# A change to a kernel

A Trainium2 kernel in raw Bass. Each change is traced through the code before it is run; then its result is given, and at the end why.

## The inputs

From the reference program:

~~~python
D_MODEL = 1024
BATCH = 1
SEQ = 128
DEPTH = 1
DEC_BATCH = 1
DEC_SEQ = 512
PAST_LEN = 128
GRID_W = 64
N_HEADS = 6
HEAD_DIM = 64
V_DIM = 2 * HEAD_DIM
ATTN_QK_WIDTH = N_HEADS * 2 * HEAD_DIM
ATTN_V_WIDTH = N_HEADS * V_DIM
N_FOURIER_GROUPS = 4
FOURIER_GROUP_DIM = 64
FOURIER_WIDTH = N_FOURIER_GROUPS * FOURIER_GROUP_DIM
IN_WIDTH = 2 * ATTN_QK_WIDTH + ATTN_V_WIDTH + FOURIER_WIDTH + 2 * D_MODEL
N_EXPERTS = 16
CAPACITY_FACTOR = 2
D_FF = 2816
ROPE_THETA = 10000.0
Q_BLOCK = 128
EPS = 1e-6
SUBLN_EPS = 1e-5
N_MOD = 6
kernel_name = 'hybrid_diffusion_diffattn_fnet_ec'
_drawn_inputs = setup_inputs
def setup_inputs(seed: int = 0) -> dict:
    key = jax.random.key(seed)
    ks = jax.random.split(key, 32)
    f32 = jnp.float32
    nrm = lambda k, shape, s: jax.random.normal(k, shape, f32) * s
    return {
        'x_prompt': nrm(ks[0], (BATCH, SEQ, D_MODEL), 1.0),
        'x_sample': nrm(ks[1], (DEC_BATCH, DEC_SEQ, D_MODEL), 1.0),
        'c': nrm(ks[2], (DEC_BATCH, D_MODEL), 1.0),
        'cache_k': nrm(ks[3], (DEC_BATCH, DEPTH, N_HEADS, PAST_LEN, 2 * HEAD_DIM), 1.0),
        'cache_v': nrm(ks[4], (DEC_BATCH, DEPTH, N_HEADS, PAST_LEN, V_DIM), 1.0),
        'c_ctx': nrm(ks[5], (D_MODEL,), 1.0),
        'w_mod': nrm(ks[6], (DEPTH, D_MODEL, N_MOD * D_MODEL), 0.5 * D_MODEL ** -0.5),
        'b_mod': nrm(ks[7], (DEPTH, N_MOD * D_MODEL), 0.02),
        'g_pre_mix': 1.0 + nrm(ks[8], (DEPTH, D_MODEL), 0.02),
        'g_post_mix': 1.0 + nrm(ks[9], (DEPTH, D_MODEL), 0.02),
        'g_pre_ffn': 1.0 + nrm(ks[10], (DEPTH, D_MODEL), 0.02),
        'g_post_ffn': 1.0 + nrm(ks[11], (DEPTH, D_MODEL), 0.02),
        'w_in': nrm(ks[12], (DEPTH, D_MODEL, IN_WIDTH), D_MODEL ** -0.5),
        'lam_q1': nrm(ks[13], (DEPTH, HEAD_DIM), 0.1),
        'lam_k1': nrm(ks[14], (DEPTH, HEAD_DIM), 0.1),
        'lam_q2': nrm(ks[15], (DEPTH, HEAD_DIM), 0.1),
        'lam_k2': nrm(ks[16], (DEPTH, HEAD_DIM), 0.1),
        'g_subln': 1.0 + nrm(ks[17], (DEPTH, V_DIM), 0.02),
        'w_proj_attn': nrm(ks[18], (DEPTH, ATTN_V_WIDTH, D_MODEL), ATTN_V_WIDTH ** -0.5),
        'w_proj_fourier': nrm(ks[19], (DEPTH, FOURIER_WIDTH, D_MODEL), FOURIER_WIDTH ** -0.5),
        'w_out': nrm(ks[20], (DEPTH, D_MODEL, D_MODEL), D_MODEL ** -0.5),
        'w_router': nrm(ks[21], (DEPTH, D_MODEL, N_EXPERTS), D_MODEL ** -0.5),
        'w_gate': nrm(ks[22], (DEPTH, N_EXPERTS, D_MODEL, D_FF), D_MODEL ** -0.5),
        'w_up': nrm(ks[23], (DEPTH, N_EXPERTS, D_MODEL, D_FF), D_MODEL ** -0.5),
        'w_down': nrm(ks[24], (DEPTH, N_EXPERTS, D_FF, D_MODEL), D_FF ** -0.5),
    }
def setup_inputs(seed=0):
    import zlib
    import numpy as np
    out = dict(_drawn_inputs(seed))
    spreads = {}
    factors = {'g_post_ffn': 8.0, 'lam_k1': 2.902, 'lam_k2': 2.874, 'g_subln': 3.295}
    for name, (base, spread) in spreads.items():
        noise = np.random.default_rng([zlib.crc32(name.encode()), seed]).standard_normal(out[name].shape)
        drawn = base * np.exp(spread * noise) if base else spread * noise
        out[name] = __import__('jax').numpy.asarray(drawn.astype(out[name].dtype))
    for name, factor in factors.items():
        out[name] = (out[name] * factor).astype(out[name].dtype)
    return out
~~~

## The kernel

This version passes the check below. Parts that the changes do not touch are left out, as marked.

~~~python
from contextlib import ExitStack
import math
import numpy as np
import concourse.bass as bass
from concourse import mybir
F32 = mybir.dt.float32
F32R = mybir.dt.float32r
U32 = mybir.dt.uint32
I32 = mybir.dt.int32
ALU = mybir.AluOpType
ACT = mybir.ActivationFunctionType
AXX = mybir.AxisListType.X
P = 128
D = 1024
KD = D // P
LAT = 512
CTX = 128
TOK = LAT + CTX
NT = TOK // P
NL = LAT // P
H = 6
DH = 64
QKV = H * 2 * DH
# ... lines 24 to 36 left out
NMB = NMOD * D // 512
# ... lines 38 to 44 left out
NITEM = H * NT
NG = H + 2
# ... lines 47 to 81 left out
    both = np.stack([np.asarray(w_gate)[0], np.asarray(w_up)[0]])
    both = both.reshape(2, E_, 2, KD // 2, P, NS, 256).transpose(1, 5, 2, 4, 3, 0, 6)
# ... lines 84 to 95 left out
def program(nc, a, o):
# ... lines 97 to 99 left out
    with ExitStack() as ctx:
        def at(name, off, shape, dt=F32):
            return nc.alloc_sbuf_tensor_at(name, shape, dt, offset=SB0 + off)
        def sem(name):
            return ctx.enter_context(nc.semaphore(name))
        ps = ctx.enter_context(nc.psum_tensor("ps", [P, 8, 512], F32))
        xn_dram = nc.dram_tensor("xn_dram", [TOK, D], F32)
        ysum_dram = nc.dram_tensor("ysum_dram", [TOK, D], F32)
        gu_ring = at("gu_ring", 0, [P, GUR, 2, 1024])
        D0 = GUR * 8192
        d_ring = [at(f"d_ring{i}", D0 + i * 4096, [P, D]) for i in range(DR)]
        RING = D0 + DR * 4096
        x1 = at("x1", RING, [P, NT, D])
        E0 = RING + NT * D * 4
        zero = at("zero", 98304, [P, D])
        qT = at("qT", 0, [P, H, TOK])
        kT = at("kT", 15360, [P, H, KEYS])
        vr = at("vr", 33792, [P, 6, QKV])
        xn = at("xn", 52224, [P, NT, D])
        oT = at("oT", 52224, [P, H, TOK])
        fmT = at("fmT", 67584, [P, 2, TOK])
        hT = at("hT", 72704, [P, KD, TOK])
        mrow1 = [at(f"mrow1_{i}", 46080 + i * 2048, [P, 512]) for i in range(2)]
        mrow2 = [at(f"mrow2_{i}", 52224 + i * 2048, [P, 512]) for i in range(2)]
        fT = at("fT", 93184, [P, 2, TOK])
        Gs = at("Gs", 98304, [P, NT, 2, 256])
        dftl = at("dftl", 108544, [P, NL, 2, LAT])
        dftc = at("dftc", 124928, [P, 2, CTX])
        chan = at("chan", 125952, [P, 256])
        w_pa = at("w_pa", 93184, [P, H, D])
        rope = at("rope", 126976, [P, NL, 2, DH])
        zr = [at(f"zr{i}", 129024 + i * 1536, [P, HALF]) for i in range(3)]
        zt = at("zt", 133632, [P, HALF])
        gw = [at(f"gw{i}", E0 + i * 9216, [P, 18, P]) for i in range(2)]
        aT = at("aT", E0 + 18432, [P, 5, LAT])
        t_f = at("t_f", E0 + 28672, [P, TOK])
        t_a = at("t_a", RING, [P, KD, TOK])
        o_sb, o_sq = at("o_sb", 117760, [P, LAT]), at("o_sq", 119808, [P, LAT])
# ... lines 138 to 144 stand in the diff
        fout = at("fout", 20480, [P, NT, D])
        ggrow2 = at("ggrow2", 40960, [P, 2, D])
        slab = [at(f"slab{i}", E0 + i * 16384, [P, KD, 512]) for i in range(3)]
        slab_x, slab_y = at("slab_x", 0, [P, KD, 512]), at("slab_y", 56320, [P, KD, 512])
        lamv = at("lamv", E0 + 49152, [P, 4 * DH])
        sil_w = at("sil_w", E0 + 50176, [P, KD, 32])
# ... lines 151 to 156 stand in the diff
        rs = at("rs", 126464, [P, 2 * NITEM])
        nl = at("nl", 126720, [P, NITEM])
        xe = at("xe", E0, [CT, D])
        yr = at("yr", E0 + 4096, [CT, D])
        xeT = at("xeT", E0 + 8192, [P, KD, CT])
        sil = at("sil", E0 + 10752, [CT, 256])
        hid = at("hid", E0 + 11776, [CT, 256])
        x_hi = at("x_hi", E0 + 14848, [P, KD, CT], F32R)
        x_lo = at("x_lo", E0 + 17408, [P, KD, CT], F32R)
        h_hi = [at(f"h_hi{i}", E0 + 19968 + 640 * i, [P, 2, CT], F32R) for i in range(3)]
        h_lo = [at(f"h_lo{i}", E0 + 12800 + 640 * i, [P, 2, CT], F32R) for i in range(3)]
        w_hi = at("w_hi", E0 + 22528, [P, WB, 2, 512], F32R)
        w_lo = at("w_lo", E0 + 22528 + WB * 4096, [P, WB, 2, 512], F32R)
        work = at("work", E0 + 47104, [E_, LAT])
        topv = at("topv", E0 + 49152, [E_, CT])
        topi = at("topi", E0 + 49472, [E_, CT], U32)
        topf = at("topf", E0 + 49792, [E_, CT])
        S0 = [E0 + 53248]
# ... lines 175 to 179 left out
        ident, pT = par[:, 0:P], par[:, P:P + 97]
# ... lines 181 to 183 left out
        GG1, GG2 = small("GG1", [P, 2, KD]), small("GG2", [P, 2, KD])
# ... lines 185 to 199 left out
        ld_par, ld_lam, ld_tab, ld_cache, ld_dft, ld_wr, ld_wp, ld_wo = (
            sem(n) for n in ("ld_par", "ld_lam", "ld_tab", "ld_cache", "ld_dft", "ld_wr", "ld_wp", "ld_wo"))
# ... lines 202 to 207 left out
        x_sq, xn_ready = sem("x_sq"), sem("xn_ready")
        lam_sum, lam_exp, lam_ready = sem("lam_sum"), sem("lam_exp"), sem("lam_ready")
        zero_set = sem("zero_set")
        xT_lat, xT_ctx = sem("xT_lat"), sem("xT_ctx")
        sil_zero, mrow_done, mrow_ready, mod_summed = (sem(n) for n in ("sil_zero", "mrow_done", "mrow_ready", "mod_summed"))
        mod_done, mod1_ready, mod2_ready = sem("mod_done"), sem("mod1_ready"), sem("mod2_ready")
        h_even, h_odd = sem("h_even"), sem("h_odd")
        z_done, z_act, z_dve = sem("z_done"), sem("z_act"), sem("z_dve")
        t_done, t_ev = sem("t_done"), sem("t_ev")
        nk_stored, nv_stored = sem("nk_stored"), sem("nv_stored")
        g_done, g_ev, fm_done, fm_ev = sem("g_done"), sem("g_ev"), sem("fm_done"), sem("fm_ev")
        s_done, negm_ready, p_ready, a_ready = sem("s_done"), sem("negm_ready"), sem("p_ready"), sem("a_ready")
        aT_done, aT_ev, pv_done, o_taken, ss_done, ss_taken, o_rstd, rT_done, oT_ev = (
            sem(n) for n in ("aT_done", "aT_ev", "pv_done", "o_taken", "ss_done", "ss_taken", "o_rstd", "rT_done", "oT_ev"))
# ... lines 222 to 227 stand in the diff
            sem(n) for n in ("h2_a", "h2_v", "lg_done", "lneg_ready", "lexp_ready", "aff_ready", "affT_done", "affT_used"))
        x2_stored = [sem(f"x2_stored{i}") for i in range(2)]
        top_ready, topT_done, idx_ready = sem("top_ready"), sem("topT_done"), sem("idx_ready")
        w_hi_ready, w_lo_ready, w_used = sem("w_hi_ready"), sem("w_lo_ready"), sem("w_used")
        x_hi_ready = sem("x_hi_ready")
        hT_hi_ready, hT_lo_ready = sem("hT_hi_ready"), sem("hT_lo_ready")
        mixer_gone, router_gone = sem("mixer_gone"), sem("router_gone")
        gu_ld = [sem(f"gu_ld{i}") for i in range(GUR)]
        d_ld = [sem(f"d_ld{i}") for i in range(DR)]
        idxg_set, idxs_set, gathered, scattered = (
            sem(n) for n in ("idxg_set", "idxs_set", "gathered", "scattered"))
        pool_turn = sem("pool_turn")
        xeT_done, xeT_ev, sil_ready, hid_ready, hidT_done, yr_ready = (
            sem(n) for n in ("xeT_done", "xeT_ev", "sil_ready", "hid_ready", "hidT_done", "yr_ready"))
# ... lines 242 to 246 left out
        v_chain = sem("v_chain")
# ... lines 248 to 283 left out
        GROUPS += [[(h, t, t) for t in range(NL)] for h in range(H)]
        items = [x for group in GROUPS for x in group]
        group_end = [sum(len(x) for x in GROUPS[:g + 1]) - 1 for g in range(NG)]
# ... lines 287 to 295 left out
        def pieces(i, part):
            n = first_piece[i] + sum(share[i][:part])
            return range(n, n + share[i][part])
        def groups_done(i, part):
            return [3 * PIECES[n][0] + PIECES[n][1] for n in pieces(i, part) if PIECES[n][2] == (9, 9, 2)[PIECES[n][1]]]
# ... lines 301 to 364 left out
        def _(sp):
# ... lines 366 to 404 left out
            for m in range(KD):
                if m < 2:
                    sp.wait_ge(z_done, len(UNITS))
                else:
                    sp.wait_ge(gate_done, 3 * (m - 1))
                if m == 2:
                    sp.dma_start(w_pa[:, :, :], a["w_proj_attn"][0].rearrange("(h p) n -> p h n", p=P)).then_inc(ld_wp, 16)
                sp.dma_start(gw[m % 2][:, :, :].rearrange("p k n -> p (k n)"), a["w_gates"][m]).then_inc(ld_gw[m % 2], 16)
            sp.wait_ge(gate_done, 3 * KD)
            sp.wait_ge(pf_ev, KD)
            sp.wait_ge(oT_ev, NG)
            sp.dma_start(wo_sb[:, :, :], w_out.rearrange("(k p) n -> p k n", p=P)).then_inc(ld_wo, 16)
            for t, m in ((NL, 1), (0, 3), (1, 4), (2, 6), (3, 7)):
                sp.wait_ge(mg_ev, m + 1)
                src = a["x_prompt"][0] if t == NL else a["x_sample"][0, t * P:(t + 1) * P]
                sp.dma_start(x1[:, home(t), :], src).then_inc(ld_x[t], 16)
            def gu_load(e, j):
                if j >= GUR:
                    sp.wait_ge(w_lo_ready, unit_no(e, place["gu", (j - GUR) // 2, 2 * ((j - GUR) % 2) + 1]) + 1)
                elif is_first(e):
                    sp.wait_ge(mixer_gone, 1)
# ... lines 426 to 430 left out
            def d_load(e, j):
                if j >= DR:
                    sp.wait_ge(w_lo_ready, unit_no(e, place["d", (j - DR) // 2, (j - DR) % 2]) + 1)
                elif is_first(e):
                    sp.wait_ge(router_gone if j >= 5 else mixer_gone, 1)
# ... lines 436 to 439 left out
                    sp.wait_ge(w_lo_ready, unit_no((e[0], e[1] - 1), place["d", b // 2, b % 2]) + 1)
                src = w_down[bass.ds(number(e), 1), j * P:(j + 1) * P, :].rearrange("o p n -> p (o n)")
                sp.dma_start(d_ring[j % DR][:, :], src).then_inc(d_ld[j % DR], 16)
            def load_expert(e):
                for s in range(NS):
                    gu_load(e, 2 * s)
                    gu_load(e, 2 * s + 1)
                    if s == 1 and not is_first(e):
                        d_load((e[0], e[1] - 1), 2 * NS - 2)
                        d_load((e[0], e[1] - 1), 2 * NS - 1)
                    if s >= 2:
                        d_load(e, 2 * s - 4)
                        d_load(e, 2 * s - 3)
                d_load(e, 2 * NS - 4)
# ... lines 454 to 459 stand in the diff
            d_load((0, E_ - 1), 2 * NS - 2)
            d_load((0, E_ - 1), 2 * NS - 1)
            sp.wait_ge(scattered, 16 * (NT + E_))
            for t in range(NT):
                sp.dma_start(fin[:, t, :], ysum_dram[t * P:(t + 1) * P, :]).then_inc(ld_fin[t], 16)
            for t in range(NT):
                sp.wait_ge(f_ready, t + 1)
                dst = y_prompt[0] if t == NL else y_sample[0, t * P:(t + 1) * P]
                sp.dma_start(dst, fout[:, t, :]).then_inc(out_stored, 16)
            sp.wait_ge(out_stored, 16 * NT)
            sp.wait_ge(nk_stored, 32)
            sp.wait_ge(nv_stored, 16)
        @block.gpsimd
        def _(pool):
            steps = [0]
            def link(ins):
                steps[0] += 1
                ins.then_inc(p_chain, 1)
                pool.wait_ge(p_chain, steps[0])
            def rstd(out, ss, n, eps):
                link(pool.tensor_scalar(out, ss, 1.0 / n, eps, ALU.mult, ALU.add))
# ... lines 481 to 486 left out
            for i, t in enumerate(TILES):
                pool.wait_ge(x_sq, i + 1)
                rstd(rsx[:, t:t + 1], ssx[:, t:t + 1], D, EPS).then_inc(x_rs, 1)
# ... lines 490 to 498 left out
            pool.dma_start(new_v[0, 0].rearrange("h s d -> s h d"),
                           vr[:, 5, :].rearrange("p (h d) -> p h d", h=H)).then_inc(nv_stored, 16)
            for g in range(NG):
                pool.wait_ge(ss_taken, g + 1)
                n = len(GROUPS[g])
                pool.tensor_tensor(o_rs[:, g, 0:n], o_rs[:, g, 0:n], mhalf[:, :].to_broadcast([P, n]),
                                   ALU.pow).then_inc(o_rstd, 1)
            for i, t in enumerate(LATE):
                pool.wait_ge(y_sq, i + 1)
                rstd(rsy[:, i:i + 1], ssy[:, i:i + 1], D, EPS).then_inc(y_rs, 1)
                pool.wait_ge(x1_sq, i + 1)
                rstd(rs2[:, i:i + 1], ss2[:, i:i + 1], D, EPS).then_inc(x1_rs, 1)
# ... lines 511 to 515 left out
            pool.sem_inc(router_gone, 1)
# ... lines 517 to 519 left out
            def scatter():
                pool.indirect_dma_start(ysum_dram[:, :], bass.IndirectOffsetOnAxis(ap=idx_s[:, :], axis=0),
                                        yr[:, :], None, compute_op=ALU.add).then_inc(scattered, 16)
# ... lines 523 to 529 left out
            with pool.Fori(0, E_ - 2) as e:
                pool.wait_ge(xeT_done, e + 2)
                pool.sem_inc(pool_turn, 1)
                pool.tensor_copy(idx_g[:, :], idxT[:, bass.ds(e + 2, 1)]).then_inc(idxg_set, 1)
                pool.wait_ge(idxg_set, e + 3)
                pool.sem_inc(pool_turn, 1)
                gather()
                pool.wait_ge(scattered, (e + NT) * 16)
                pool.sem_inc(pool_turn, 1)
                pool.tensor_copy(idx_s[:, :], idxT[:, bass.ds(e, 1)]).then_inc(idxs_set, 1)
                pool.wait_ge(idxs_set, e + 1)
                pool.sem_inc(pool_turn, 1)
                pool.wait_ge(yr_ready, e + 2)
                pool.sem_inc(pool_turn, 1)
# ... lines 544 to 551 left out
            for t in range(NT):
                pool.wait_ge(f_sq, t + 1)
                rstd(rsx[:, t:t + 1], ssx[:, t:t + 1], D, EPS).then_inc(f_rs, 1)
        @block.tensor
        def _(pe):
            def mm(out, lhsT, rhs, first, last, **kw):
                return pe.matmul(out, lhsT, rhs, start=first, stop=last, **kw)
            def x_lat(k):
                for t in range(NL):
                    last = pe.transpose(ps[:, k % 4, t * P:(t + 1) * P], xn[:, t, k * P:(k + 1) * P], ident)
# ... lines 562 to 565 left out
            def mod_rows(i):
# ... lines 567 to 571 left out
                for k0 in range(0, KD, 4):
                    for j in range(4):
                        last = mm(ps[32 * j:32 * j + 32, 6 + i % 2, :], sil_w[:, k0 + j, :], slab_of("mod", i)[:, k0 + j, :],
                                  k0 == 0, k0 > 0)
                last.then_inc(mrow_done, 1)
            def mod_T(i):
# ... lines 578 to 581 left out
                for m in range(4):
                    last = pe.transpose(ps[:, (4 if i < N_M1 else 6) + i % 2, m * P:(m + 1) * P],
                                        mrow[:, m * P:(m + 1) * P], ident)
# ... lines 585 to 592 left out
            for k in range(KD):
                last = pe.transpose(ps[:, 4 + k // 4, (k % 4) * P:(k % 4 + 1) * P], xn[:, NL, k * P:(k + 1) * P],
                                    ident)
# ... lines 596 to 598 left out
            def f_part(c, k, c0, c1):
                return mm(ps[:, bank(c if c0 == 0 else 2 + c), 0:c1 - c0], slab_of("in", 0)[:, k, c * P:(c + 1) * P],
# ... lines 601 to 618 left out
            for c in range(2):
                for k in range(KD):
                    last = f_part(c, k, LAT, TOK)
                last.then_inc(z_done, 1)
            def transposes(j):
# ... lines 624 to 630 left out
                for h in range(3):
                    last = pe.transpose(b[:, h * P:(h + 1) * P], src[:, h * P:(h + 1) * P], ident)
                last.then_inc(t_done, 1)
            for u, (kind, n, half, t) in enumerate(UNITS):
# ... lines 635 to 640 left out
                for k in range(KD):
                    last = mm(ps[:, bank(u), 0:HALF], hT[:, k, t * P:(t + 1) * P], slab_of("in", n)[:, k, 0:HALF],
# ... lines 643 to 657 left out
            for t in range(NT):
                for c in range(2):
                    if g >= 3:
                        pe.wait_ge(g_ev, g - 2)
                    mm(ps[:, 4 + g % 3, 0:256], fT[:, c, t * P:(t + 1) * P], chan[:, :], True, True).then_inc(g_done, 1)
# ... lines 663 to 665 left out
            for c in range(2):
                for i in range(2 * NL):
                    t, part = divmod(i, 2)
                    last = mm(ps[:, c, :], Gs[:, t, c, part * P:(part + 1) * P], dftl[:, t, part, :], i == 0,
                              i == 2 * NL - 1)
                last.then_inc(fm_done, 1)
            for c in range(2):
                for part in range(2):
                    last = mm(ps[:, 2 + c, 0:CTX], Gs[:, NL, c, part * P:(part + 1) * P], dftc[:, part, :], part == 0,
                              part == 1)
# ... lines 676 to 680 left out
            def scores(i):
# ... lines 682 to 685 left out
                for x0 in range(k0, k1, 512):
                    x1_ = min(x0 + 512, k1)
                    for c in range(2):
                        last = mm(ps[:, 2 * c + (x0 - k0) // 512, 0:x1_ - x0],
# ... lines 690 to 692 left out
            def turn(i, part):
                if part == 0:
                    pe.wait_ge(a_ready, i + 1)
                if parts_before(i) + part >= 1:
                    pe.wait_ge(aT_ev, parts_before(i) + part)
                blocks = [0] if parts_of(i) == 1 else [(0, 1, 2), (3, 4)][part]
                for n, j in enumerate(blocks):
                    last = pe.transpose(ps[:, 4, n * P:(n + 1) * P], pr[2 * (i % 2) + 1][:, j * P:(j + 1) * P], ident)
                last.then_inc(aT_done, 1)
            def values(g):
                pe.wait_ge(aT_ev, parts_before(group_end[g] + 1))
                h, t, _ = GROUPS[g][0]
                if t == NL:
                    for h_, _, x in GROUPS[g]:
                        last = mm(ps[:, 4, x * P:(x + 1) * P], vr[:, 5, h_ * P:(h_ + 1) * P], aT[:, 0, x * P:(x + 1) * P],
                                  True, True)
                else:
                    for j in range(5):
                        last = mm(ps[:, 4, :], vr[:, j, h * P:(h + 1) * P], aT[:, j, :], j == 0, j == 4)
                last.then_inc(pv_done, 1)
            def squares(g, i):
# ... lines 714 to 716 left out
                for x in range(len(GROUPS[g])):
                    last = mm(ps[:, 4, x:x + 1], o_sq[:, x * P:(x + 1) * P], one[:, :], True, True)
                last.then_inc(ss_done, 1)
            def spread(g, i):
                pe.wait_ge(o_rstd, g + 1)
                pe.wait_ge(aT_ev, parts_before(min(i - 1, NITEM)))
                for x in range(len(GROUPS[g])):
                    last = pe.transpose(ps[:, 4, x * P:(x + 1) * P], o_rs[:, g, x:x + 1].to_broadcast([P, P]), ident)
                last.then_inc(rT_done, 1)
            def gate_piece(n):
# ... lines 727 to 737 left out
                if x < many:
                    mm(ps[:, 5 + g % 2, :], lhs[:, x, :], rhs[:, x, 0:LAT], x == 0, x == many - 1)
                    return
                for k in range(4 * (x - many), min(4 * (x - many) + 4, many)):
                    last = mm(ps[:, 7, (g % 2) * P:(g % 2 + 1) * P], lhs[:, k, :], rhs[:, k, LAT:TOK], k == 0, k == many - 1)
                if k == many - 1:
                    last.then_inc(gate_done, 1)
# ... lines 745 to 755 left out
                if 1 <= i <= NITEM:
                    if i - 2 in group_end:
                        pe.wait_ge(o_taken, group_end.index(i - 2) + 1)
                    if i - 3 in group_end:
                        pe.wait_ge(ss_taken, group_end.index(i - 3) + 1)
                    if i - 4 in group_end:
                        pe.wait_ge(oT_ev, group_end.index(i - 4) + 1)
                    turn(i - 1, 0)
                for n in pieces(i, 1):
                    gate_piece(n)
                if 1 <= i <= NITEM and parts_of(i - 1) == 2:
                    turn(i - 1, 1)
                for n in pieces(i, 2):
                    gate_piece(n)
            pe.wait_ge(oT_ev, NG)
# ... lines 771 to 807 stand in the diff
                pe.wait_ge(x2_ready, i + 1)
                if i >= 1:
                    pe.wait_ge(h2_a, i)
                    pe.wait_ge(h2_v, i)
                for k in range(KD):
                    last = pe.transpose(ps[:, 4 + k // 4, (k % 4) * P:(k % 4 + 1) * P],
                                        row[i % 2][:, k * P:(k + 1) * P], ident)
                last.then_inc(x2_T, 1)
            def router(i):
                if i == 0:
                    pe.wait_ge(ld_wr, 16)
                pe.wait_ge(h2_a, i + 1)
                pe.wait_ge(h2_v, i + 1)
                if i >= 1:
                    pe.wait_ge(lexp_ready, i)
                for k in range(KD):
                    last = mm(ps[:, 6, 0:E_], h2T[i % 2][:, k, :], w_r[:, k, :], k == 0, k == KD - 1)
                last.then_inc(lg_done, 1)
            def aff_T(i):
                t = LATE[i]
                pe.wait_ge(aff_ready, i + 1)
                if t == NL:
                    pe.wait_ge(affT_used, 1)
                dst = ps[0:E_, 7, 0:P] if t == NL else ps[0:E_, 7, t * P:(t + 1) * P]
                pe.transpose(dst, aff[i % 2][:, :], ident).then_inc(affT_done, 1)
            for i in range(NT):
                out_proj(i, 0)
                if i == NT - 1:
                    x2_T_(i - 1)
                out_proj(i, 1)
                if 1 <= i < NT - 1:
                    x2_T_(i - 1)
                if i >= 2:
# ... lines 841 to 846 stand in the diff
            aff_T(NT - 2)
            x2_T_(NT - 1)
            router(NT - 1)
            aff_T(NT - 1)
            pe.wait_ge(top_ready, 1)
            pe.transpose(ps[0:CT, 5, 0:E_], topf[:, :], par[0:E_, 0:E_])
            pe.transpose(ps[0:CT, 5, E_:2 * E_], topv[:, :], par[0:E_, 0:E_]).then_inc(topT_done, 1)
            pe.wait_ge(idx_ready, 1)
            def split_product(e, n, out, lhs, first, last_):
                slot = unit_slot(e, n)
                pe.wait_ge(w_hi_ready, unit_no(e, n) + 1)
                for a_ in range(2):
                    hi, lo = lhs(a_)
                    mm(out(a_), hi, w_hi[:, slot, a_, :], first(a_), False)
                    mm(out(a_), lo, w_hi[:, slot, a_, :], False, False)
                pe.wait_ge(w_lo_ready, unit_no(e, n) + 1)
                for a_ in range(2):
                    ins = mm(out(a_), lhs(a_)[0], w_lo[:, slot, a_, :], False, last_(a_))
# ... lines 865 to 931 left out
            for c in range(2):
                for k in range(KD):
                    last = pe.transpose(ps[:, 2 * c + k // 4, (k % 4) * P:(k % 4 + 1) * P],
                                        GG2[:, c, k:k + 1].to_broadcast([P, P]), ident)
            last.then_inc(gg2_done, 1)
        @block.scalar
        def _(act):
# ... lines 939 to 945 left out
            def mod_copy(i):
# ... lines 947 to 950 left out
                act.activation(mrow[:, :], ps[:, 6 + i % 2, :], ACT.Copy).then_inc(mrow_ready, 1)
# ... lines 952 to 959 left out
            for k in range(4, KD):
                last = act.activation(hT[:, k, LAT:TOK], ps[:, 4 + k // 4, (k % 4) * P:(k % 4 + 1) * P], ACT.Identity,
# ... lines 962 to 965 left out
            def t_copy(j):
# ... lines 967 to 970 left out
                if kind == "q":
                    act.activation(qT[:, h0:h0 + 3, t * P:(t + 1) * P], b, ACT.Copy, scale=DH ** -0.5).then_inc(t_ev, 1)
                else:
                    act.activation(kT[:, h0:h0 + 3, P + t * P:2 * P + t * P], b, ACT.Copy).then_inc(t_ev, 1)
            for u, (kind, n, half, t) in enumerate(UNITS):
                if kind == "f" or kind == "v" or t == NL:
                    act.wait_ge(z_done, u + 1)
                if kind == "f":
                    c0, c1 = (0, LAT) if t < NL else (LAT, TOK)
                    act.activation(fT[:, half, c0:c1], ps[:, bank(u), 0:c1 - c0], ACT.Copy).then_inc(z_act, 1)
                elif kind == "v":
                    act.activation(vr[:, t + 1, half * HALF:(half + 1) * HALF], ps[:, bank(u), 0:HALF],
                                   ACT.Copy).then_inc(z_act, 1)
                elif t == NL:
# ... lines 985 to 987 left out
                    act.activation(zr[j % 3][:, :], ps[:, bank(u), 0:HALF], ACT.Copy).then_inc(z_act, 1)
# ... lines 989 to 992 left out
            for c in range(2):
                act.wait_ge(fm_done, c + 1)
                act.activation(fmT[:, c, 0:LAT], ps[:, c, :], ACT.Copy).then_inc(fm_ev, 1)
            for c in range(2):
                act.wait_ge(fm_done, c + 3)
                act.activation(fmT[:, c, LAT:TOK], ps[:, 2 + c, 0:CTX], ACT.Copy).then_inc(fm_ev, 1)
# ... lines 999 to 1009 left out
            def turned(i, part):
                x = items[i][2]
                act.wait_ge(aT_done, parts_before(i) + part + 1)
                g = next(g for g in range(NG) if i <= group_end[g])
                if g >= 1 and x == 0:
                    act.wait_ge(pv_done, g)
                j0, n = (0, 1) if parts_of(i) == 1 else ((0, 3), (3, 2))[part]
                act.activation(aT[:, j0:j0 + n, x * P:(x + 1) * P], ps[:, 4, 0:n * P].rearrange("p (j q) -> p j q", j=n),
                               ACT.Copy).then_inc(aT_ev, 1)
            def o_take(g):
                act.wait_ge(pv_done, g + 1)
# ... lines 1021 to 1025 left out
                act.activation(o_sb[:, 0:w], ps[:, 4, 0:w], ACT.Copy).then_inc(o_taken, 1)
            def half_tanh(g):
# ... lines 1028 to 1030 left out
                act.wait_ge(gate_done, g + 1)
# ... lines 1032 to 1035 left out
                act.activation(buf[:, LAT:TOK], ps[:, 7, (g % 2) * P:(g % 2 + 1) * P], ACT.Tanh,
                               scale=0.5).then_inc(sig_done, 1)
            for i in range(SLOTS):
                if i < NITEM:
                    exps(i)
                if i - 2 in group_end:
                    o_take(group_end.index(i - 2))
                for g in groups_done(i, 0):
                    half_tanh(g)
                if 1 <= i <= NITEM:
                    turned(i - 1, 0)
                for g in groups_done(i, 1):
                    half_tanh(g)
                if 1 <= i <= NITEM and parts_of(i - 1) == 2:
                    turned(i - 1, 1)
# ... lines 1051 to 1058 stand in the diff
                    act.wait_ge(x2_T, i - 1)
                    act.wait_ge(x2_stored[i % 2], 16 * (i // 2))
                b = 2 * (i % 2)
                act.activation(row[i % 2][:, :], ps[:, b:b + 2, :].rearrange("p b n -> p (b n)"), ACT.Square, scale=0.5,
                               accum_out=ssy[:, i:i + 1]).then_inc(y_sq, 1)
            def x1_square(i):
                act.wait_ge(x1_ready, i + 1)
                act.activation(row[i % 2][:, :], x1[:, home(LATE[i]), :], ACT.Square,
                               accum_out=ss2[:, i:i + 1]).then_inc(x1_sq, 1)
            def h2_high(i):
                c = cond(LATE[i])
                act.wait_ge(x2_T, i + 1)
                if i >= 2:
                    act.wait_ge(lg_done, i - 1)
                for k in range(4, KD):
# ... lines 1074 to 1096 left out
            def high(e, unit, of):
# ... lines 1098 to 1106 left out
                act.activation(unit_dst(w_hi, unit_slot(e, n)), unit_src(unit), ACT.Copy).then_inc(w_hi_ready, 1)
# ... lines 1108 to 1112 left out
            def h_high(e, s, at_):
# ... lines 1114 to 1120 left out
                act.activation(h_hi[s % 3][:, :, :].rearrange("p f c -> p (f c)"), ps[:, 7, 0:2 * CT],
                               ACT.Copy).then_inc(hT_hi_ready, 1)
            def tokens_high(e, n):
# ... lines 1124 to 1126 left out
                act.activation(x_hi[:, :, :], xeT[:, :, :], ACT.Copy).then_inc(x_hi_ready, 1)
            def result_out(e, at_):
                act.wait_ge(w_used, unit_no(at_, place["d", NS - 1, 1]) + (1 + WB))
                act.wait_ge(scattered, val(e, 16, 16 * NT))
                gate = gT[:, bass.ds(number(e), 1)]
                act.activation(yr[:, :], ps[0:CT, 5:7, :].rearrange("p b n -> p (b n)"), ACT.Copy,
                               scale=gate).then_inc(yr_ready, 1)
# ... lines 1134 to 1160 left out
            act.sem_inc(yr_ready, 1)
# ... lines 1162 to 1172 left out
            for b in range(4):
                act.activation(ggrow2[:, b // 2, (b % 2) * 512:(b % 2 + 1) * 512], ps[:, b, :],
                               ACT.Copy).then_inc(gg2_ev, 1)
# ... lines 1176 to 1179 left out
        def _(dve):
            steps = [0]
            def link(ins):
                steps[0] += 1
                ins.then_inc(v_chain, 1)
                dve.wait_ge(v_chain, steps[0])
            for t in TILES:
                dve.wait_ge(x_rs, TILES.index(t) + 1)
                dve.tensor_scalar(xn[:, t, :], x1[:, home(t), :], rsx[:, t:t + 1], None, ALU.mult).then_inc(xn_ready, 1)
            def gain(out, col, gcol, plus):
                for c in range(2):
                    last = dve.scalar_tensor_tensor(out[:, c, :], modT[:, col:col + KD, c], plus,
                                                    pT[:, gcol:gcol + KD], ALU.add, ALU.mult)
                return last
            def mod_sum(i):
                dve.wait_ge(mod_done, i + 1)
                parts = ps[:, (4 if i < N_M1 else 6) + i % 2, :].rearrange("p (m j x) -> p m x j", m=4, j=4)
                dve.tensor_reduce(modT[:, 4 * i:4 * i + 4, :], parts[:, :, 0:2, :], AXX, ALU.add).then_inc(mod_summed, 1)
            def mod_bias(m0, m1):
                return dve.tensor_tensor(modT[:, m0:m1, :], modT[:, m0:m1, :],
                                         pT[:, m0:m1].unsqueeze(2).to_broadcast([P, m1 - m0, 2]), ALU.add)
# ... lines 1201 to 1203 left out
            link(mod_bias(0, 2 * KD))
            gain(A1, SC1, G_PRE_MIX, 1.0).then_inc(mod1_ready, 1)
            dve.wait_ge(mod1_ready, 1)
            for k in range(0, KD, 2):
                dve.wait_ge(xT_lat, k + 1)
                dve.tensor_scalar(hT[:, k, 0:LAT], ps[:, k % 4, :], A1[:, 0, k:k + 1], modT[:, SH1 + k, 0:1],
                                  ALU.mult, ALU.add).then_inc(h_even, 1)
            dve.wait_ge(xT_ctx, 1)
            for k in range(4):
                last = dve.tensor_scalar(hT[:, k, LAT:TOK], ps[:, 4 + k // 4, (k % 4) * P:(k % 4 + 1) * P],
                                         A1[:, 1, k:k + 1], modT[:, SH1 + k, 1:2], ALU.mult, ALU.add)
            last.then_inc(h_even, 1)
            dve.wait_ge(ld_par, 16)
            dve.tensor_scalar(gsub[:, :], pT[:, 96:97], 1.0 - LAM_INIT, None, ALU.mult)
            dve.wait_ge(ld_lam, 16)
            for i in range(2):
                dve.tensor_tensor_reduce(zt[:, DH * i:DH * (i + 1)], lamv[:, 2 * i * DH:(2 * i + 1) * DH],
                                         lamv[:, (2 * i + 1) * DH:(2 * i + 2) * DH], 1.0, 0.0,
                                         ALU.mult, ALU.add, lsum[:, i:i + 1]).then_inc(lam_sum, 1)
            dve.wait_ge(lam_exp, 1)
            dve.tensor_scalar(nlam[:, :], lexp[:, 1:2], lexp[:, 0:1], LAM_INIT, ALU.subtract, ALU.subtract)
            dve.wait_ge(ld_tab, 16)
            def rotate(j, u):
# ... lines 1227 to 1234 left out
                cos = rope[:, t, 0, :].unsqueeze(1).to_broadcast([P, 6, DH])
                dve.tensor_tensor(z[:, :].rearrange("p (g d) -> p g d", d=DH), b.rearrange("p (g d) -> p g d", d=DH),
                                  cos, ALU.mult)
# ... lines 1238 to 1242 left out
                for x in range(2):
                    last = dve.tensor_tensor(t5[:, :, :, x, :], b5[:, :, :, 1 - x, :],
                                             s4[:, :, x, :].unsqueeze(1).to_broadcast([P, 6, 2, DH // 4]), ALU.mult)
                link(last)
                dve.tensor_tensor(z[:, :], z[:, :], zt[:, :], ALU.add).then_inc(z_dve, 1)
# ... lines 1248 to 1253 left out
            link(mod_bias(2 * KD, NMOD * KD))
            gain(A2, SC2, G_PRE_FFN, 1.0)
            for c in range(2):
                dve.scalar_tensor_tensor(GG1[:, c, :], modT[:, GT1:GT1 + KD, c], 0.5, pT[:, G_POST_MIX:G_POST_MIX + KD],
                                         ALU.mult, ALU.mult)
# ... lines 1259 to 1273 left out
            def combine(i):
# ... lines 1275 to 1278 left out
                link(dve.reciprocal(rs[:, n:n + 2], psumr[:, n:n + 2]))
                link(dve.tensor_tensor(nl[:, i:i + 1], rs[:, n + 1:n + 2], nlam[:, :], ALU.mult))
                link(dve.tensor_scalar(p1[:, 0:w], p1[:, 0:w], nl[:, i:i + 1], None, ALU.mult))
                dve.scalar_tensor_tensor(p1[:, 0:w], p0[:, 0:w], rs[:, n:n + 1], p1[:, 0:w],
                                         ALU.mult, ALU.add).then_inc(a_ready, 1)
            def mean_square(g):
                n = len(GROUPS[g])
                dve.wait_ge(ss_done, g + 1)
                dve.tensor_scalar(o_rs[:, g, 0:n], ps[:, 4, 0:n], 1.0 / (2 * DH), SUB_EPS, ALU.mult,
                                  ALU.add).then_inc(ss_taken, 1)
            def normed(g):
# ... lines 1290 to 1292 left out
                if t == NL:
                    out = oT[:, h:h + n, LAT:TOK]
                    dve.scalar_tensor_tensor(out, o_sb[:, 0:n * P].rearrange("p (j q) -> p j q", j=n), gsub[:, 0:1],
                                             ps[:, 4, 0:n * P].rearrange("p (j q) -> p j q", j=n), ALU.mult,
                                             ALU.mult).then_inc(oT_ev, 1)
                else:
                    dve.scalar_tensor_tensor(oT[:, h, 0:LAT], o_sb[:, :], gsub[:, 0:1], ps[:, 4, :], ALU.mult,
                                             ALU.mult).then_inc(oT_ev, 1)
            def fourier_gated(g):
# ... lines 1302 to 1305 left out
                dve.wait_ge(gate_done, g + 1)
                dve.scalar_tensor_tensor(mT[:, m, 0:LAT], t_f[:, 0:LAT], 1.0, ps[:, 5 + g % 2, :], ALU.add, ALU.mult)
                dve.scalar_tensor_tensor(mT[:, m, LAT:TOK], t_f[:, LAT:TOK], 1.0, ps[:, 7, (g % 2) * P:(g % 2 + 1) * P],
                                         ALU.add, ALU.mult).then_inc(pf_ev, 1)
            for i in range(SLOTS):
                if i < NITEM:
                    maxima(i)
                if i - 3 in group_end:
                    mean_square(group_end.index(i - 3))
                if i - 4 in group_end:
                    normed(group_end.index(i - 4))
                for g in groups_done(i, 0):
                    fourier_gated(g)
                if i < NITEM:
                    combine(i)
                for g in groups_done(i, 1):
# ... lines 1322 to 1337 stand in the diff
                if i == 0:
                    dve.wait_ge(gg_ev, 4)
                dve.wait_ge(ld_x[t], 32)
                dve.wait_ge(y_rs, i + 1)
                dve.scalar_tensor_tensor(row[i % 2][:, :], ps[:, b:b + 2, :].rearrange("p b n -> p (b n)"),
                                         rsy[:, i:i + 1], ggrow[:, cond(t), :], ALU.mult, ALU.mult).then_inc(y_used, 1)
                dve.wait_ge(y_used, i + 1)
                dve.tensor_tensor(x1[:, home(t), :], x1[:, home(t), :], row[i % 2][:, :], ALU.add).then_inc(x1_ready, 1)
            def scaled(i):
                t = LATE[i]
                dve.wait_ge(x1_rs, i + 1)
                dve.tensor_scalar(row[i % 2][:, :], x1[:, home(t), :], rs2[:, i:i + 1], None, ALU.mult).then_inc(x2_ready, 1)
            def h2_low(i):
                c = cond(LATE[i])
                dve.wait_ge(x2_T, i + 1)
                if i >= 2:
                    dve.wait_ge(lg_done, i - 1)
                for k in range(4):
                    last = dve.tensor_scalar(h2T[i % 2][:, k, :], ps[:, 4 + k // 4, (k % 4) * P:(k % 4 + 1) * P],
                                             A2[:, c, k:k + 1], modT[:, SH2 + k, c:c + 1], ALU.mult, ALU.add)
# ... lines 1358 to 1361 left out
            def affinity(i):
                dve.wait_ge(lexp_ready, i + 1)
                link(dve.reciprocal(lrec[:, i:i + 1], lden[:, i:i + 1]))
                dve.tensor_scalar(aff[i % 2][:, :], aff[i % 2][:, :], lrec[:, i:i + 1], None,
                                  ALU.mult).then_inc(aff_ready, 1)
            def choose(work, n, c0, r, more):
                v8, i8 = topv[:, c0 + 8 * r:c0 + 8 * r + 8], topi[:, c0 + 8 * r:c0 + 8 * r + 8]
                link(dve.max(v8, work[:, 0:n]))
                link(dve.max_index(i8, v8, work[:, 0:n]))
                if more:
                    link(dve.match_replace(work[:, 0:n], v8, work[:, 0:n], -1.0))
# ... lines 1373 to 1399 left out
            link(dve.tensor_copy(work_c[:, :], ps[0:E_, 7, 0:P]))
# ... lines 1401 to 1403 left out
            dve.tensor_scalar(topf[:, CL:CT], topi[:, CL:CT], float(LAT), None, ALU.add).then_inc(top_ready, 1)
# ... lines 1405 to 1408 left out
            def tokens_scaled(e):
                dve.wait_ge(xeT_done, val(e, 1, 1))
                for c, (c0, c1) in enumerate(((0, CL), (CL, CT))):
                    src = ps[:, 3:5, 0:4 * CT].rearrange("p b (k c) -> p b k c", k=4)[:, :, :, c0:c1]
                    dst = xeT[:, :, :].rearrange("p (b k) c -> p b k c", b=2)[:, :, :, c0:c1]
                    gain_ = A2[:, c, :].rearrange("p (b k) -> p b k", b=2).unsqueeze(3).to_broadcast([P, 2, 4, c1 - c0])
                    dve.tensor_tensor(dst, src, gain_, ALU.mult).then_inc(x_mul, 1)
            def tokens_shifted(e):
                dve.wait_ge(x_mul, val(e, 2, 2))
                for c, (c0, c1) in enumerate(((0, CL), (CL, CT))):
                    dst = xeT[:, :, c0:c1]
                    shift = modT[:, SH2:SH2 + KD, c:c + 1].to_broadcast([P, KD, c1 - c0])
                    dve.tensor_tensor(dst, dst, shift, ALU.add).then_inc(x_add, 1)
            def tokens_low(e):
                dve.wait_ge(x_hi_ready, val(e, 1, 1))
                dve.tensor_tensor(x_lo[:, :, :], xeT[:, :, :], x_hi[:, :, :].bitcast(F32), ALU.subtract).then_inc(xeT_ev, 1)
            def low(e, unit):
# ... lines 1426 to 1428 left out
                dve.tensor_tensor(unit_dst(w_lo, slot), unit_src(unit), unit_dst(w_hi, slot).bitcast(F32),
                                  ALU.subtract).then_inc(w_lo_ready, 1)
            def gated(e, s):
# ... lines 1432 to 1434 left out
                dve.tensor_tensor(hid[:, :], sil[:, :], ps[0:CT, s % 3, 256:512], ALU.mult).then_inc(hid_ready, 1)
            def h_low(e, s):
                dve.wait_ge(hT_hi_ready, val(e, NS, s + 1))
                dve.tensor_tensor(h_lo[s % 3][:, :, :].rearrange("p f c -> p (f c)"), ps[:, 7, 0:2 * CT],
                                  h_hi[s % 3][:, :, :].rearrange("p f c -> p (f c)").bitcast(F32),
                                  ALU.subtract).then_inc(hT_lo_ready, 1)
# ... lines 1441 to 1478 left out
            for t in range(NT):
                dve.wait_ge(f_rs, t + 1)
                link(dve.scalar_tensor_tensor(fout[:, t, :], fin[:, t, :], rsx[:, t:t + 1], ggrow2[:, cond(t), :],
                                              ALU.mult, ALU.mult))
                dve.tensor_tensor(fout[:, t, :], fout[:, t, :], x1[:, home(t), :], ALU.add).then_inc(f_ready, 1)
# ... lines 1484 to 1486 left out
_OUTS = [(1, CTX, D), (1, LAT, D), (1, 1, H, CTX, 2 * DH), (1, 1, H, CTX, 2 * DH)]
# ... lines 1488 to 1511 left out
~~~

## The check

Each version is built for the chip and then run in the instruction-level simulator with its race detector on. The run must end, and the outputs must be finite and agree with the reference within bounds. A version can fail by a data race, a semaphore race, a deadlock, NaN or inf, wrong values, a read of memory that it has not written, or a refusal by the build. The simulator fills memory that was never written with NaN and refuses most reads of bytes that still belong to an earlier tile. The race detector takes semaphore waits and drains, with what follows from them, as order. Queue order serves between TensorE's matmuls and transposes, except in the row-tile case below; on another engine it does not order a compute instruction's write after an earlier compute instruction's read, whatever the distance. It also counts as data races, when nothing orders them, two engines on one PSUM bank and 32-partition quadrant, reads included; two matmuls from different row tiles of one tiling mode into one bank and quadrant; and two Pool instructions in which different Q7 cores both read or both write the same 16 partitions, the cores being counted from each operand's start partition. A wait on an engine's compute instruction covers its earlier compute instructions. Most reads of SBUF or PSUM bytes last written under another tensor's name are refused, padding included.

## Change 1, to the kernel above

~~~diff
--- before.py
+++ after.py
@@ -138,7 +138,7 @@
         t_pa = at("t_pa", 117760, [P, TOK])
         o_rs = at("o_rs", 124416, [P, NG, 4])
         B0 = D0 + 5 * 4096
-        ggrow = at("ggrow", B0, [P, 2, D])
+        ggrow = at("ggrow", 33792, [P, 2, D])
         row = [at(f"row{i}", B0 + 8192 + i * 4096, [P, D]) for i in range(2)]
         h2T = [at(f"h2T{i}", B0 + 16384 + i * 4096, [P, KD, P]) for i in range(2)]
         fin = at("fin", 0, [P, NT, D])
@@ -151,6 +151,8 @@
         wo_sb = at("wo_sb", E0, [P, KD, D])
         M0 = E0 + 32768
         mT = at("mT", M0, [P, KD, TOK])
+        wo_hi, wo_lo = at("wo_hi", 0, [P, KD, D], F32R), at("wo_lo", E0, [P, KD, D], F32R)
+        mT_hi, mT_lo = at("mT_hi", 72704, [P, KD, TOK], F32R), at("mT_lo", M0, [P, KD, TOK], F32R)
         pr = [at(f"pr{i}", 126976 + i * 2560, [P, TOK]) for i in range(3)] + [at("pr3", 121856, [P, TOK])]
         negm = at("negm", 125952, [P, 2 * NITEM])
         psumr = at("psumr", 126208, [P, 2 * NITEM])
@@ -222,6 +224,7 @@
         gate_done, sig_done, pf_ev, pa_done, mg_ev = (
             sem(n) for n in ("gate_done", "sig_done", "pf_ev", "pa_done", "mg_ev"))
         gg_done, gg_ev = sem("gg_done"), sem("gg_ev")
+        m_hi, m_lo, wo_hi_ready, wo_lo_ready = (sem(n) for n in ("m_hi", "m_lo", "wo_hi_ready", "wo_lo_ready"))
         y_done, y_sq, y_used, x1_ready, x1_sq, x2_ready, x2_T = (
             sem(n) for n in ("y_done", "y_sq", "y_used", "x1_ready", "x1_sq", "x2_ready", "x2_T"))
         h2_a, h2_v, lg_done, lneg_ready, lexp_ready, aff_ready, affT_done, affT_used = (
@@ -454,6 +457,7 @@
                 d_load(e, 2 * NS - 3)
             sp.wait_ge(nk_stored, 32)
             sp.wait_ge(nv_stored, 16)
+            sp.wait_ge(y_used, NT)
             load_expert((0, 0))
             with sp.Fori(0, E_ - 1) as turn:
                 load_expert((turn, 1))
@@ -771,37 +775,41 @@
             pe.wait_ge(ld_wp, 16)
             pe.wait_ge(p_ready, 2 * NITEM)
             for m in range(KD):
-                if m < 4:
+                if m >= 2:
+                    pe.wait_ge(mg_ev, m - 1)
+                for k in range(H):
+                    mm(ps[:, m % 2, :], w_pa[:, k, m * P:(m + 1) * P], oT[:, k, 0:LAT], k == 0, k == H - 1)
+                for k in range(H):
+                    last = mm(ps[:, 2 + m % 2, 0:P], w_pa[:, k, m * P:(m + 1) * P], oT[:, k, LAT:TOK], k == 0, k == H - 1)
+                last.then_inc(pa_done, 1)
+                if m == 0:
                     gate_taken(pe, 3 * KD - 1)
                     gate_taken(pe, 3 * KD - 2)
-                else:
-                    pe.wait_ge(mg_ev, m - 3)
-                for k in range(H):
-                    mm(ps[:, m % 4, :], w_pa[:, k, m * P:(m + 1) * P], oT[:, k, 0:LAT], k == 0, k == H - 1)
-                for k in range(H):
-                    last = mm(ps[:, 4 + m % 4, 0:P], w_pa[:, k, m * P:(m + 1) * P], oT[:, k, LAT:TOK], k == 0, k == H - 1)
-                last.then_inc(pa_done, 1)
-            pe.wait_ge(mg_ev, KD)
-            for c in range(2):
-                for k in range(KD):
-                    last = pe.transpose(ps[:, 2 * c + k // 4, (k % 4) * P:(k % 4 + 1) * P],
-                                        GG1[:, c, k:k + 1].to_broadcast([P, P]), ident)
-                    if k == 0 and c == 0:
-                        last.then_inc(mixer_gone, 1)
-            last.then_inc(gg_done, 1)
+                    for c in range(2):
+                        for k in range(KD):
+                            last = pe.transpose(ps[:, 4 + 2 * c + k // 4, (k % 4) * P:(k % 4 + 1) * P],
+                                                GG1[:, c, k:k + 1].to_broadcast([P, P]), ident)
+                    last.then_inc(gg_done, 1)
             def out_proj(i, part):
                 t = LATE[i]
                 if i == 0 and part == 0:
-                    pe.wait_ge(ld_wo, 16)
                     pe.wait_ge(gg_ev, 4)
                 if i >= 2 and part == 0:
                     pe.wait_ge(y_used, i - 1)
+                if i == 0 and part == 0:
+                    pe.wait_ge(mg_ev, KD)
                 for n in range(2):
                     for k in range(KD):
                         if (n == 1 and k >= 4) != (part == 1):
                             continue
-                        last = mm(ps[:, 2 * (i % 2) + n, :], mT[:, k, t * P:(t + 1) * P],
-                                  wo_sb[:, k, n * 512:(n + 1) * 512], k == 0, k == KD - 1)
+                        if i == 0 and n == 0:
+                            pe.wait_ge(m_lo, k + 1)
+                            pe.wait_ge(wo_lo_ready, k + 1)
+                        out = ps[:, 2 * (i % 2) + n, :]
+                        hi, lo = mT_hi[:, k, t * P:(t + 1) * P], mT_lo[:, k, t * P:(t + 1) * P]
+                        mm(out, hi, wo_hi[:, k, n * 512:(n + 1) * 512], k == 0, False)
+                        mm(out, lo, wo_hi[:, k, n * 512:(n + 1) * 512], False, False)
+                        last = mm(out, hi, wo_lo[:, k, n * 512:(n + 1) * 512], False, k == KD - 1)
                 if part == 1:
                     last.then_inc(y_done, 1)
             def x2_T_(i):
@@ -841,6 +849,7 @@
                     router(i - 2)
                 if i >= 3:
                     aff_T(i - 3)
+            pe.sem_inc(mixer_gone, 1)
             pe.sem_inc(w_used, WB)
             router(NT - 2)
             aff_T(NT - 3)
@@ -1051,8 +1060,21 @@
                 for g in groups_done(i, 2):
                     half_tanh(g)
             act.wait_ge(gg_done, 1)
+            act.wait_ge(pv_done, NG)
             for b in range(4):
-                act.activation(ggrow[:, b // 2, (b % 2) * 512:(b % 2 + 1) * 512], ps[:, b, :], ACT.Copy).then_inc(gg_ev, 1)
+                act.activation(ggrow[:, b // 2, (b % 2) * 512:(b % 2 + 1) * 512], ps[:, 4 + b, :], ACT.Copy).then_inc(gg_ev, 1)
+            def merged_high(m):
+                act.wait_ge(mg_ev, m + 1)
+                act.wait_ge(gate_done, 3 * KD)
+                act.activation(mT_hi[:, m, :], mT[:, m, :], ACT.Copy).then_inc(m_hi, 1)
+            def out_high(k):
+                act.wait_ge(ld_wo, 16)
+                act.activation(wo_hi[:, k, :], wo_sb[:, k, :], ACT.Copy).then_inc(wo_hi_ready, 1)
+            for m in range(KD):
+                merged_high(m)
+                if 2 <= m < 6:
+                    out_high(2 * m - 4)
+                    out_high(2 * m - 3)
             def y_square(i):
                 act.wait_ge(y_done, i + 1)
                 if i >= 2:
@@ -1322,16 +1344,27 @@
                     fourier_gated(g)
                 for g in groups_done(i, 2):
                     fourier_gated(g)
+            def merged_low(m):
+                dve.wait_ge(m_hi, m + 1)
+                dve.tensor_tensor(mT_lo[:, m, :], mT[:, m, :], mT_hi[:, m, :].bitcast(F32), ALU.subtract).then_inc(m_lo, 1)
+            def out_low(k):
+                dve.wait_ge(wo_hi_ready, k + 1)
+                dve.tensor_tensor(wo_lo[:, k, :], wo_sb[:, k, :], wo_hi[:, k, :].bitcast(F32),
+                                  ALU.subtract).then_inc(wo_lo_ready, 1)
             dve.wait_ge(sig_done, 2 * KD)
             for m in range(KD):
                 dve.wait_ge(pa_done, m + 1)
                 gate = t_a[:, KD - 1 - m, :]
-                if m >= 1:
-                    dve.wait_ge(mg_ev, m)
                 dve.scalar_tensor_tensor(t_pa[:, 0:LAT], gate[:, 0:LAT], 1.0, ps[:, m % 4, :], ALU.add, ALU.mult)
                 link(dve.scalar_tensor_tensor(t_pa[:, LAT:TOK], gate[:, LAT:TOK], 1.0, ps[:, 4 + m % 4, 0:P], ALU.add,
                                               ALU.mult))
                 dve.tensor_tensor(mT[:, m, :], mT[:, m, :], t_pa[:, :], ALU.add).then_inc(mg_ev, 1)
+                if m >= 1:
+                    merged_low(m - 1)
+                if 3 <= m < 7:
+                    out_low(2 * m - 6)
+                    out_low(2 * m - 5)
+            merged_low(KD - 1)
             def residual(i):
                 t = LATE[i]
                 b = 2 * (i % 2)
~~~

### Trace

Step 1. The hunks, in the diff's order.
- `ggrow` moves from `B0` to byte 33792, 8192 bytes, ending at 41984.
- New F32R tensors: `wo_hi` at 0 (32768 bytes), `wo_lo` at E0 (on `wo_sb`), `mT_hi` at 72704 (20480 bytes), `mT_lo` at M0 (on `mT`).
- New semaphores `m_hi`, `m_lo`, `wo_hi_ready`, `wo_lo_ready`.
- SP waits `y_used, NT` before `load_expert((0, 0))`.
- PE attention projection: banks change from `m % 4` / `4 + m % 4` to `m % 2` / `2 + m % 2`, and the `mg_ev` wait becomes `m - 1` from m = 2. The GG1 transposes move to just after m = 0, into banks 4 to 7. `out_proj` uses three products per k.
- PE increments `mixer_gone` after the out_proj loop.
- ACT waits `pv_done, NG`, copies ggrow from `ps[:, 4 + b, :]`, and gains `merged_high` and `out_high`.
- DVE gains `merged_low` and `out_low` and loses `if m >= 1: dve.wait_ge(mg_ev, m)`.

Step 2. ggrow at 33792 lies over `vr` (33792 to 52224). The last readers of vr on PE are the `values` products, and ACT now waits `pv_done, NG` before its copies. The store of `vr[:, 5, :]` to `new_v` is waited for by SP (`nv_stored`), but not on ACT's printed lines. Bytes 33792 to 41984 in vr are rows 0, 1 and part of 2 (3072 bytes each); row 5 begins at 33792 + 15360 = 49152, outside ggrow. This placement is clear of the store.

Step 3. wo_hi covers 0 to 32768, over qT and kT. PE reads them in `scores`, all issued before the last `values`, so pv_done at NG covers those reads. The `new_k` store's source is in left-out lines, so its relation to kT cannot be checked. mT_hi covers 72704 to 93184, exactly the old hT, whose last gate reader is covered by `act.wait_ge(gate_done, 3 * KD)`.

Step 4. Ring loads: does SP overwrite wo_hi while PE still reads it? SP waits `y_used, NT`. Row NT - 1 is used only after `y_done` NT, which follows all the output products, as the visible `y_used` chain implies. The later `mixer_gone` waits on SP then meet the increment that PE issues after the loop. No cycle appears: PE reaches that increment without needing a ring load on its printed lines.

Step 5. Operands of the split: both factors are F32R, and the lows are formed from `.bitcast(F32)` views, in the same form as the expert code's `x_lo`. `mT_lo[:, m, :]` is written in place over `mT[:, m, :]` after ACT has read it (`m_hi, m + 1`). The same holds for `wo_lo` after `wo_hi_ready, k + 1`. PE waits `m_lo, k + 1` and `wo_lo_ready, k + 1` for k = 0 to 7. The counts: ACT runs out_high(0,1), (2,3), (4,5), (6,7) at m = 2 to 5, and DVE runs out_low in the same pairs at m = 3 to 6. Both reach 8.

Step 6. Deadlock between ACT and DVE? DVE at m = 1 raises mg_ev to 2, then waits m_hi 1, which ACT gives after mg_ev 1. At m = 3 DVE wants wo_hi_ready 1 and 2; ACT gives them after merged_high(2), which wants mg_ev 3, already raised. At m = 6 DVE wants wo_hi_ready 8; ACT gives that after merged_high(5), which wants mg_ev 6. No cycle.

Step 7. Do the projection's banks match its reader? PE now writes `ps[:, m % 2, :]` and `ps[:, 2 + m % 2, 0:P]`. The DVE context lines remain `ps[:, m % 4, :]` and `ps[:, 4 + m % 4, 0:P]`. By hand:
- m = 0: PE writes banks 0 and 2; DVE reads 0 and 4.
- m = 1: PE writes 1 and 3; DVE reads 1 and 5.
- m = 2: PE writes 0 and 2; DVE reads 2 and 6, so its latent operand is not the product in bank 0.
- m = 7: PE writes 1 and 3; DVE reads 3 and 7.
The context operand is wrong on every trip, and the latent operand is wrong for m = 2, 3, 6 and 7. That alone would make the values wrong.

Step 8. Is the m = 0 read also unordered with a writer? PE increments pa_done to 1, passes `gate_taken`, and transposes GG1 into `ps[:, 4 + 2 * c + k // 4, ...]`; c = 0, k = 0 to 3 fills bank 4, columns 0:512. DVE waits `pa_done, 1` and reads bank 4, columns 0:128. Could `gate_taken` hold PE until that read ends? Its body is left out, but the earlier version called it before the m = 0 products, which come before pa_done 1. A wait on this DVE read there would have hung, so it cannot supply the order. PE's first wait on mg_ev is `mg_ev, m - 1` at m = 2, after the transposes. Nor does DVE wait for `gg_done` before its read. PE writes and DVE reads one bank on all four quadrants, unordered. The Trainium skill's PSUM page says two engines on one bank and quadrant at once raise a collision, and the check counts that as a data race.

Step 9. ACT against DVE: ACT reads banks 4 to 7 for ggrow after gg_done, while DVE reads bank 5 at m = 1 after pa_done 2. At m = 1 the printed lines have no wait on either side against the other before `merged_low(0)`, so this is another two-engine bank pair.

Step 10. The removed DVE wait. `t_pa` is one buffer. At m = 1 the first `scalar_tensor_tensor` writes `t_pa[:, 0:LAT]`; the tensor_tensor of m = 0 read `t_pa[:, :]` and raised mg_ev to 1. What now orders them? pa_done 2 carries no mg_ev wait, since PE waits only from m = 2. The `link` of m = 0 comes before that tensor_tensor. No merged_low runs at m = 0. Nothing orders them.

Step 11. A middle trip, m = 4: mg_ev 4 is needed. Available are pa_done 5, which implies mg_ev 3; merged_low(2) at m = 3, whose m_hi 3 implies mg_ev 3; and out_low(0) and (1), with wo_hi_ready 2, also implying mg_ev 3. All are one short. For m = 7, out_low at m = 6 implies mg_ev 6, and 7 is needed. The new waits do not replace the removed one, and DVE queue order does not order a write after an earlier read under this check.

Step 12. Ranking. The bank mismatch gives both an unordered PE/DVE pair in bank 4 (step 8) and wrong operands (step 7). The t_pa pair (steps 10 and 11) is a second independent race. The races are present at m = 0 and m = 1 and should be reported while the program runs; the wrong values would only show at the final comparison. The stale banks hold finite earlier results under the same tensor `ps`, so a refused read is unlikely to come first. The forecast is a data race.

Verdict before the run: it fails with a data race (chance of passing: 2 in 100).

### Result

The version failed with a data race.

~~~text
PsumBankConflict: PSUM bank conflict (core 0): DVE READ(ps) and the earlier PE WRITE(ps) both use PSUM bank 4, partitions 0-31, and nothing orders them: the earlier instruction is PE instruction #1180 and engine DVE is only synchronized with PE instructions through #1176.
Prior Instruction I-2484 :  PE Matmult out=[dt.float32@ps_set+2432:[[4096, 128], [1, 128]]] in=[dt.float32@par_142_set:[[225, 128], [1, 128]], dt.float32@GG1_147_set+3:[[16, 128], [0, 128]]] start_tensor_calc=True stop_tensor_calc=True is_transpose=True tile_size=(128, 128) tile_position=(0, 0) 
Current Instruction I-7201 : DVE TensorScalarPtr out=[dt.float32@t_pa_92_set+512:[[640, 128], [1, 128]]] in=[dt.float32@t_a_89_set+4992:[[5120, 128], [1, 128]], 1, dt.float32@ps_set+2048:[[4096, 128], [1, 128]]] op0=AluOpType.add reverse0=False op1=AluOpType.mult reverse1=False apply_transpose=False is_tensor_scalar_addr=False is_scalar_tensor_tensor=True is_tensor_tensor_scan=False negate_second_output=False  update:S[v_chain]++1
  Fil
~~~

## Trying a fix

Step 8 found it: DVE read ps+2048 (bank 4, m = 0: t_a+4992), PE #1180 wrote ps+2432 from GG1+3, k = 3; pa_done covers #1176. Step 7 gives the cure, reading the written banks; step 10's t_pa race needs the mg_ev wait back. The message is cut.

~~~diff
--- before.py
+++ after.py
@@ -1356,6 +1356,8 @@
                 dve.wait_ge(pa_done, m + 1)
                 gate = t_a[:, KD - 1 - m, :]
-                dve.scalar_tensor_tensor(t_pa[:, 0:LAT], gate[:, 0:LAT], 1.0, ps[:, m % 4, :], ALU.add, ALU.mult)
-                link(dve.scalar_tensor_tensor(t_pa[:, LAT:TOK], gate[:, LAT:TOK], 1.0, ps[:, 4 + m % 4, 0:P], ALU.add,
+                if m >= 1:
+                    dve.wait_ge(mg_ev, m)
+                dve.scalar_tensor_tensor(t_pa[:, 0:LAT], gate[:, 0:LAT], 1.0, ps[:, m % 2, :], ALU.add, ALU.mult)
+                link(dve.scalar_tensor_tensor(t_pa[:, LAT:TOK], gate[:, LAT:TOK], 1.0, ps[:, 2 + m % 2, 0:P], ALU.add,
                                               ALU.mult))
                 dve.tensor_tensor(mT[:, m, :], mT[:, m, :], t_pa[:, :], ALU.add).then_inc(mg_ev, 1)
~~~

DVE now reads banks 0 to 3, as PE writes them, while GG1 and the ggrow copies keep banks 4 to 7. PE's `mg_ev, m - 1` covers the read at m - 2 before a bank is reused. The restored wait names an increment already issued, so it adds no cycle. What remains is a hidden fault in the new placements, such as `wo_hi` over a source of the left-out `new_k` store, or in the left-out ring sizes; neither looks likely. Chance of passing: 83 in 100.

The patched version passed the check.

The run confirms the patch as a whole, in the check only; it was not run on a chip. It cures the bank fault: DVE reads the banks PE writes. The restored wait cures the `t_pa` pair by the code, but no run tested it alone. The split, placements and early transposes stay; given up is the wait's removal. Restoring PE's banks instead would take back the bank move.

## Why change 1 failed

The rule is the check's: two engines on one PSUM bank and quadrant need an order between them, reads included. Before the change, the DVE lines matched PE's banks, and the GG1 transposes came after `pe.wait_ge(mg_ev, KD)`, in banks 0 to 3.

The second fault by the code is on `t_pa`: on DVE, queue order does not order a write after an earlier read, so the reuse needs a wait. The deleted `dve.wait_ge(mg_ev, m)` gave it.

The PSUM page says such a bank collision raises an error on trn2 and can corrupt the read. A chip would be harmed anyway, because by the code DVE multiplies by the wrong bank (not run).

The trace in hindsight. The forecast was right. Step 8 decided it and named the pair the message prints; step 7 found the bank mismatch behind it, and its counts hold. Step 8 argued around the left-out `gate_taken` body; the message settles that no order came from it. Step 3 left the `new_k` store open; the patched version keeps that placement and the check reported nothing there. The `t_pa` race of steps 10 and 11 never showed in a message, since the first run stopped at the m = 0 read. The patched version restores `dve.wait_ge(mg_ev, m)`, so it lacks that fault, and the ggrow bank overlap of step 9 too.

To carry over. When a producer's PSUM bank formula changes, evaluate the consumer's formula for each trip beside it, and compare the banks with whatever now fills the freed ones. When a wait on the same engine is deleted, count whether what remains still orders the accesses that need it.
